# A change to a kernel

A Trainium2 kernel in raw Bass. Each change is traced through the code before it is run; then its result is given, and at the end why.

## The inputs

From the reference program:

~~~python
D_MODEL = 1024
BATCH = 1
SEQ = 1024
DEPTH = 1
MIX_WIDTH = D_MODEL
ATTN_HEADS = 8
HEAD_DIM = 64
ATTN_WIDTH = ATTN_HEADS * HEAD_DIM
CONV_WIDTH = MIX_WIDTH - ATTN_WIDTH
CONV_KERNEL = 31
IN_COLS = 3 * ATTN_WIDTH + 2 * CONV_WIDTH
Q_BLOCK = 128
PEER_HEADS = 8
PEER_KEY_DIM = 128
PEER_HALF = PEER_KEY_DIM // 2
N_KEYS = 128
N_EXPERTS = N_KEYS * N_KEYS
PEER_TOPK = 16
PEER_CHUNK = 128
EPS = 1e-6
kernel_name = "hymba_sbattn_conformer_peer"
_drawn_inputs = setup_inputs
def setup_inputs(seed: int = 0) -> dict:
    key = jax.random.key(seed)
    ks = jax.random.split(key, 16)
    f32 = jnp.float32
    n = lambda k, shape, s: (jax.random.normal(k, shape, f32) * s)
    gain = lambda k, shape: 1.0 + 0.01 * jax.random.normal(k, shape, f32)
    return {
        "x": jax.random.normal(ks[0], (BATCH, SEQ, D_MODEL), f32),
        "norm_mix_g": gain(ks[1], (DEPTH, D_MODEL)),
        "w_in": n(ks[2], (DEPTH, D_MODEL, IN_COLS), D_MODEL ** -0.5),
        "q_norm_g": gain(ks[3], (DEPTH, HEAD_DIM)),
        "k_norm_g": gain(ks[4], (DEPTH, HEAD_DIM)),
        "attn_out_g": gain(ks[5], (DEPTH, ATTN_WIDTH)),
        "conv_w": n(ks[6], (DEPTH, CONV_KERNEL, CONV_WIDTH), CONV_KERNEL ** -0.5),
        "conv_b": n(ks[7], (DEPTH, CONV_WIDTH), 0.01),
        "conv_ln_g": gain(ks[8], (DEPTH, CONV_WIDTH)),
        "conv_ln_b": n(ks[9], (DEPTH, CONV_WIDTH), 0.01),
        "w_out": n(ks[10], (DEPTH, MIX_WIDTH, D_MODEL), MIX_WIDTH ** -0.5),
        "norm_ffn_g": gain(ks[11], (DEPTH, D_MODEL)),
        "peer_wq": n(ks[12], (DEPTH, D_MODEL, PEER_HEADS * PEER_KEY_DIM), D_MODEL ** -0.5),
        "peer_k1": n(ks[13], (DEPTH, PEER_HEADS, N_KEYS, PEER_HALF), PEER_HALF ** -0.5),
        "peer_k2": n(ks[14], (DEPTH, PEER_HEADS, N_KEYS, PEER_HALF), PEER_HALF ** -0.5),
        "peer_u": n(jax.random.fold_in(ks[15], 0), (DEPTH, N_EXPERTS, D_MODEL), D_MODEL ** -0.5),
        "peer_v": n(jax.random.fold_in(ks[15], 1), (DEPTH, N_EXPERTS, D_MODEL), PEER_HEADS ** -0.5),
    }
def setup_inputs(seed=0):
    import zlib
    import numpy as np
    out = dict(_drawn_inputs(seed))
    spreads = {}
    factors = {'norm_mix_g': 3.718,
     'q_norm_g': 6.516,
     'k_norm_g': 7.229,
     'attn_out_g': 23.767,
     'conv_b': 13.901,
     'conv_ln_g': 33.823,
     'conv_ln_b': 34.447,
     'norm_ffn_g': 21.361}
    for name, (base, spread) in spreads.items():
        noise = np.random.default_rng([zlib.crc32(name.encode()), seed]).standard_normal(out[name].shape)
        drawn = base * np.exp(spread * noise) if base else spread * noise
        out[name] = __import__('jax').numpy.asarray(drawn.astype(out[name].dtype))
    for name, factor in factors.items():
        out[name] = (out[name] * factor).astype(out[name].dtype)
    return out
~~~

## The kernel

This version passes the check below. Parts that the changes do not touch are left out, as marked.

~~~python
import numpy as np
import concourse.bass as bass
from concourse import mybir
F32 = mybir.dt.float32
BF16 = mybir.dt.bfloat16
I32 = mybir.dt.int32
U32 = mybir.dt.uint32
ALU = mybir.AluOpType
ACT = mybir.ActivationFunctionType
AXX = mybir.AxisListType.X
P = 128
SEQ, D = 1024, 1024
CHUNKS = SEQ // P
KT_D = D // P
HEADS, HD = 8, 64
AW = HEADS * HD
CW = D - AW
# ... lines 18 to 22 left out
BANK = 512
# ... lines 24 to 59 left out
def hold(eng, sem, value, passed):
    eng.wait_ge(sem, value)
    eng.sem_inc(passed, 1)
def later(i):
    return not isinstance(i, int) or i > 0
# ... lines 65 to 74 left out
def build(nc, x, norm_mix_g, w_in, q_norm_g, k_norm_g, attn_out_g, conv_w, conv_b, conv_ln_g,
# ... lines 76 to 81 left out
    vals = keep.tile("vals", [P, CHUNKS, AW], F32)
    keys_bd = keep.tile("keys_bd", [P, PH, 2 * NKEYS], F32)
    NVEC = KT_D + 4 * CB + 2
# ... lines 85 to 87 left out
    w_kept = keep.tile("w_kept", [P, KT_D, D], F32)
    actT = keep.tile("actT", [P, KT_D, P], F32)
# ... lines 90 to 92 left out
    h_res = keep.tile("h_res", [P, D], F32)
    g_ffn = keep.tile("g_ffn", [P, D], F32)
    hn_next = keep.tile("hn_next", [P, D], F32)
# ... lines 96 to 100 left out
    attT = late.tile("attT", [P, CHUNKS, P], F32)
# ... lines 102 to 107 left out
    assert late.at - keep.at <= 2 * KT_D * BANK * 4
    wo_sb = late.tile("wo_sb", [P, KT_D, D], F32)
    g_mix = vec[:, 0:KT_D]
    g_attn = vec[:, KT_D:KT_D + AB]
    b_conv = vec[:, KT_D + AB:KT_D + 2 * AB]
    g_ln = vec[:, KT_D + 2 * AB:KT_D + 3 * AB]
    b_ln = vec[:, KT_D + 3 * AB:KT_D + 4 * AB]
    g_q = vec[:, NVEC - 2:NVEC - 1]
    g_k = vec[:, NVEC - 1:NVEC]
    qT_spill = nc.dram_tensor("qT_spill", [CHUNKS, P, AW], F32, kind="Internal").ap()
    hT_spill = nc.dram_tensor("hT_spill", [P, CB, HALO + SEQ], F32, kind="Internal").ap()
    psum = nc.alloc_psum_tensor("psum", [P, 8, BANK], F32)
# ... lines 120 to 186 left out
    S.index8 = nc.alloc_semaphore("index8")
    S.replaced = nc.alloc_semaphore("replaced")
    S.top16 = nc.alloc_semaphore("top16")
    S.index16 = nc.alloc_semaphore("index16")
    S.top_floated = nc.alloc_semaphore("top_floated")
    S.cand_done = nc.alloc_semaphore("cand_done")
    S.best8 = nc.alloc_semaphore("best8")
    S.bindex8 = nc.alloc_semaphore("bindex8")
    S.breplaced = nc.alloc_semaphore("breplaced")
    S.best16 = nc.alloc_semaphore("best16")
    S.bindex16 = nc.alloc_semaphore("bindex16")
    S.split = nc.alloc_semaphore("split")
    S.split_f = nc.alloc_semaphore("split_f")
    S.matched = nc.alloc_semaphore("matched")
    S.picked = nc.alloc_semaphore("picked")
    S.looked = nc.alloc_semaphore("looked")
    S.experts_done = nc.alloc_semaphore("experts_done")
    S.g_shifted = nc.alloc_semaphore("g_shifted")
    S.g_exped = nc.alloc_semaphore("g_exped")
    S.g_summed = nc.alloc_semaphore("g_summed")
    S.g_recip = nc.alloc_semaphore("g_recip")
    S.gates_done = nc.alloc_semaphore("gates_done")
    S.taken = nc.alloc_semaphore("taken")
    S.experts_live = nc.alloc_semaphore("experts_live")
    S.gates_live = nc.alloc_semaphore("gates_live")
    S.dve_passed = nc.alloc_semaphore("dve_passed")
    phase0(nc, S, keep.at, psum, ident, ident_b, mask_band, kT, vals, keys_bd, w_kept, wo_sb, actT, qT,
           conv_in, acc, vec, iota16, taps, g_mix, g_attn, b_conv, g_ln, b_ln, g_q, g_k, qT_spill,
           hT_spill, x, norm_mix_g, w_in, q_norm_g, k_norm_g, attn_out_g, conv_w, conv_b, conv_ln_g,
           conv_ln_b, w_out, norm_ffn_g, peer_wq, peer_k1, peer_k2)
    phase1(nc, S, late.at, psum, ident, ident_b, mask_band, kT, vals, keys_bd, w_kept, wo_sb, actT, qT,
           conv_in, acc, iota16, taps, g_attn, b_conv, g_ln, b_ln, qT_spill, hT_spill, x,
           w_out, peer_u, peer_v, out)
def phase0(nc, S, base, psum, ident, ident_b, mask_band, kT, vals, keys_bd, w_kept, wo_sb, actT, qT,
           conv_in, acc, vec, iota16, taps, g_mix, g_attn, b_conv, g_ln, b_ln, g_q, g_k, qT_spill,
           hT_spill, x, norm_mix_g, w_in, q_norm_g, k_norm_g, attn_out_g, conv_w, conv_b, conv_ln_g,
           conv_ln_b, w_out, norm_ffn_g, peer_wq, peer_k1, peer_k2):
    m = Map(nc, base)
    GROUPS = COLS // BANK
    Q, K, V, A, G = range(GROUPS)
    ORDER = (Q, K, A, G, V)
    w_sb = m.tile("w_sb", [P, GROUPS, KT_D, BANK], F32)
    x_in = m.tile("x_in", [P, D], F32)
    xn = m.tile("xn", [P, D], F32)
    xnT = m.tile("xnT", [P, KT_D, P], F32)
    squares = m.tile("squares", [P, 2 * AW], F32)
    qn, kn = squares[:, 0:AW], squares[:, AW:]
    qT_out = m.tile("qT_out", [P, AW], F32)
    sig = m.tile("sig", [P, CW], F32)
    glu = m.tile("glu", [P, CW], F32)
    hT_out = m.tile("hT_out", [P, CB, P], F32)
    before = m.tile("before", [P, CB, HALO], F32)
    rows = m.tile("rows", [P, P], F32)
    taps_row = m.tile("taps_row", [TAPS, CW], F32)
    keys = S.h_res[:, :].rearrange("p (h a d) -> p h a d", h=PH, a=2)
    x_stat = m.tile("x_stat", [P, 4], F32)
    qk_stat = m.tile("qk_stat", [P, 4, 2 * HEADS], F32)
    soft = S.hn_next
    relu_attT = S.h_res
    bn = m.tile("first_bn", [P, 6], F32)
    ln_stat = m.tile("first_ln_stat", [P, 8], F32)
    assert m.at <= nc.sbuf_usable_end
    NVEC = vec.shape[1]
    ps = [psum[:, b, :] for b in (0, 1, 0, 4, 1)]
    z_ps = psum[:, 2:4, :].rearrange("p b n -> p (b n)")
    X, Y = psum[:, 2, :], psum[:, 3, :]
    tA, tB, tC = psum[:, 5, :], psum[:, 6, :], psum[:, 7, :]
    sem = nc.alloc_semaphore
    small_in, w_loaded = sem("small_in"), [sem(f"w_loaded{g}") for g in range(GROUPS)]
    x_loaded, consts, zeroed, setup_T, setup_copied = (
        sem("x_loaded"), sem("consts"), sem("zeroed"), sem("setup_T"), sem("setup_copied"))
    x_squared, x_meaned, x_rooted, x_recip, x_normed = (
        sem("x_squared"), sem("x_meaned"), sem("x_rooted"), sem("x_recip"), sem("x_normed"))
    xT_ready, xT_copied = sem("xT_ready"), sem("xT_copied")
    projected = [sem(f"projected{g}") for g in range(GROUPS)]
    qk_squared, qk_summed, qk_meaned, qk_rooted, qk_recip, q_normed, k_normed = (
        sem("qk_squared"), sem("qk_summed"), sem("qk_meaned"), sem("qk_rooted"), sem("qk_recip"),
        sem("q_normed"), sem("k_normed"))
    qT_ready, kT_ready, hT_ready = sem("qT_ready"), sem("kT_ready"), sem("hT_ready")
    qT_copied, kT_copied, hT_copied, v_copied = (
        sem("qT_copied"), sem("kT_copied"), sem("hT_copied"), sem("v_copied"))
    gated, glu_done = sem("gated"), sem("glu_done")
    qT_stored, hT_stored, zeros_stored = sem("qT_stored"), sem("hT_stored"), sem("zeros_stored")
    keys_in, keys_T, keys_copied = sem("keys_in"), sem("keys_T"), sem("keys_copied")
    NSMALL = 8
    PENULT, LAST = CHUNKS - 2, CHUNKS - 1
    xT = lambda i: x_in[:, :].rearrange("p (k t) -> p k t", t=P) if isinstance(i, int) and i == LAST else xnT
    o_norm, cn = soft[:, 0:AW], soft[:, AW:]
    TAPS_EARLY = TAPS // 2
    def block_of(a):
        n = a % 2 * (HEADS // 2) + a // 2
        return slice(n * P, (n + 1) * P)
    with nc.Block() as block:
        @block.sync
        def _(sp):
            sp.dma_start(x_in[:, :], x[0, 0:P, :]).then_inc(x_loaded, 16)
            r = 0
            for v, n in ((norm_mix_g, KT_D), (attn_out_g, AB), (conv_b, CB), (conv_ln_g, CB),
                         (conv_ln_b, CB)):
                sp.dma_start(rows[r:r + n, :], v[0, :].rearrange("(n p) -> n p", p=P)).then_inc(small_in, 16)
                r += n
            for v in (q_norm_g, k_norm_g):
                sp.dma_start(rows[r:r + 1, :].rearrange("o (two d) -> o two d", two=2),
                             v[0:1, :].unsqueeze(1).to_broadcast([1, 2, HD])).then_inc(small_in, 16)
# ... lines 291 to 298 stand in the diff
                sp.wait_ge(x_normed, i + 1)
                sp.dma_start(x_in[:, :], x[0, bass.ds((i + 1) * P, P), :]).then_inc(x_loaded, 16)
            def store_q(i):
                sp.wait_ge(qT_copied, i + 1)
                sp.dma_start(qT_spill[bass.ds(i, 1), :, :].rearrange("o p n -> (o p) n"),
                             qT_out[:, :]).then_inc(qT_stored, 16)
            def store_h(i):
                sp.wait_ge(hT_copied, i + 1)
                sp.dma_start(hT_spill[:, :, bass.ds(i * P + HALO, P)], hT_out[:, :, :]).then_inc(hT_stored, 16)
            next_x(0)
            sp.wait_ge(zeroed, 6)
            sp.dma_start(hT_spill[:, :, 0:HALO], before[:, :, :]).then_inc(zeros_stored, 16)
            store_q(0)
            store_h(0)
            sp.wait_ge(qT_stored, 16)
            sp.dma_start(qT[:, :, :].rearrange("p b t -> p (b t)"), qT_spill[0]).then_inc(S.q_in, 16)
            sp.wait_ge(zeros_stored, 16)
            sp.wait_ge(hT_stored, 16)
            sp.dma_start(conv_in[:, :, :], hT_spill[:, :, 0:HALO + P]).then_inc(S.c_in, 16)
            sp.dma_start(w_kept[:, :, :], w_out[0].rearrange("(k p) n -> p k n", p=P)).then_inc(S.wo_loaded, 16)
            sp.dma_start(S.g_ffn[:, :], norm_ffn_g[0:1, :].to_broadcast([P, D])).then_inc(S.g_loaded, 16)
            with sp.Fori(1, CHUNKS - 3) as i:
                next_x(i)
                store_q(i)
                store_h(i)
            next_x(CHUNKS - 3)
            sp.wait_ge(S.attended, HEADS)
            sp.dma_start(S.h_res[:, :], x[0, 0:P, :]).then_inc(S.x_in, 16)
            store_q(CHUNKS - 3)
            store_h(CHUNKS - 3)
            next_x(PENULT)
            sp.wait_ge(S.mixed, 1)
            sp.dma_start(w_kept[:, :, :], peer_wq[0].rearrange("(k p) n -> p k n", p=P)).then_inc(S.wq_loaded, 16)
            store_q(PENULT)
            store_h(PENULT)
            store_q(LAST)
            sp.wait_ge(projected[V], CHUNKS)
            sp.dma_start(wo_sb[:, :, :], w_out[0].rearrange("(k p) n -> p k n", p=P)).then_inc(S.wo_loaded, 16)
            store_h(LAST)
            sp.wait_ge(qT_stored, 16 * CHUNKS)
            sp.wait_ge(hT_stored, 16 * CHUNKS)
        @block.gpsimd
        def _(pool):
            nc.gpsimd.memset(ident[:, :], 0.0).then_inc(zeroed, 1)
            nc.gpsimd.memset(mask_band[:, :], 0.0).then_inc(zeroed, 1)
            pool.wait_ge(zeroed, 2)
            nc.gpsimd.affine_select(out=ident[:, :], in_=ident[:, :], compare_op=ALU.not_equal, fill=1.0,
                                    base=0, pattern=[[-1, P]], channel_multiplier=1).then_inc(consts, 1)
            nc.gpsimd.affine_select(out=mask_band[:, :], in_=mask_band[:, :], compare_op=ALU.is_gt, fill=NEG,
                                    base=MASK_SPAN, pattern=[[-1, MASK_SPAN + SEQ]],
                                    channel_multiplier=1).then_inc(consts, 1)
            nc.gpsimd.iota(iota16[:, :], pattern=[[1, TOPK]], base=0, channel_multiplier=0,
                           allow_small_or_imprecise_dtypes=True).then_inc(consts, 1)
            pool.wait_ge(consts, 3)
            nc.gpsimd.tensor_copy(ident_b[:, :], ident[:, :]).then_inc(consts, 1)
            nc.gpsimd.memset(kT[:, :, :], 0.0).then_inc(zeroed, 1)
            nc.gpsimd.memset(vals[:, :, :], 0.0).then_inc(zeroed, 1)
            nc.gpsimd.memset(keys_bd[:, :, :], 0.0).then_inc(zeroed, 1)
            nc.gpsimd.memset(before[:, :, :], 0.0).then_inc(zeroed, 1)
        @block.tensor
        def _(pe):
            pe.wait_ge(consts, 4)
            pe.wait_ge(small_in, 16 * NSMALL)
            nc.tensor.transpose(tC[:, 0:NVEC], rows[0:NVEC, :], ident[0:NVEC, 0:NVEC])
            for c in range(CB):
                last = nc.tensor.transpose(tC[:, P + c * 32:P + c * 32 + TAPS],
                                           taps_row[:, c * P:(c + 1) * P], ident[0:TAPS, 0:TAPS])
            last.then_inc(setup_T, 1)
            def transpose_keys():
                pe.wait_ge(keys_in, 32)
                for h in range(PH):
                    last = nc.tensor.transpose((X, Y)[h // 4][:, (h % 4) * P:(h % 4 + 1) * P],
                                               keys[:, h, :, :].rearrange("p a d -> p (a d)"), ident[:, :])
                last.then_inc(keys_T, 1)
            def transpose_x(i):
                pe.wait_ge(x_normed, i + 1)
                if not isinstance(i, int) or i:
                    pe.wait_ge(qT_copied, i)
                    pe.wait_ge(kT_copied, i)
                for k in range(KT_D):
                    last = nc.tensor.transpose((tA, tB)[k // 4][:, (k % 4) * P:(k % 4 + 1) * P],
                                               xn[:, k * P:(k + 1) * P], ident[:, :])
                    if k % 4 == 3:
                        last.then_inc(xT_ready, 1)
            def project(i, g):
                if isinstance(i, int) and i == 0:
                    pe.wait_ge(w_loaded[g], 16)
                if isinstance(i, int) and i >= PENULT:
                    pe.wait_ge(*{Q: (q_normed, i) if i == LAST else (v_copied, i),
                                 K: (k_normed, i) if i == LAST else (gated, i),
                                 A: (glu_done, i),
                                 G: (gated, i) if i == LAST else (k_normed, LAST + 1),
                                 V: (v_copied, i) if i == LAST else (q_normed, LAST + 1)}[g])
                elif g == V:
                    pe.wait_ge(q_normed, i + 1)
                elif g == G:
                    pe.wait_ge(k_normed, i + 1)
# ... lines 396 to 401 stand in the diff
                                            start=k == 0, stop=k == KT_D - 1)
                last.then_inc(projected[g], 1)
            def transpose_qk(i):
                pe.wait_ge(xT_copied, KT_D * (i + 1))
                pe.wait_ge(q_normed, i + 1)
                for b in range(AB):
                    last = nc.tensor.transpose(tA[:, b * P:(b + 1) * P], qn[:, b * P:(b + 1) * P], ident[:, :])
                last.then_inc(qT_ready, 1)
                pe.wait_ge(k_normed, i + 1)
                for b in range(AB):
                    last = nc.tensor.transpose(tB[:, b * P:(b + 1) * P], kn[:, b * P:(b + 1) * P], ident[:, :])
                last.then_inc(kT_ready, 1)
            def transpose_glu(i):
                pe.wait_ge(setup_copied, 2)
                if not isinstance(i, int) or i:
                    pe.wait_ge(hT_copied, i)
                pe.wait_ge(glu_done, i + 1)
                for c in range(CB):
                    last = nc.tensor.transpose(tC[:, c * P:(c + 1) * P], glu[:, c * P:(c + 1) * P], ident[:, :])
                last.then_inc(hT_ready, 1)
            def first_scores():
                pe.wait_ge(S.q_in, 16)
                pe.wait_ge(keys_copied, 4)
                for a in range(HEADS):
                    lo = HD * (a % 2)
                    nc.tensor.matmul(z_ps[:, block_of(a)], qT[lo:lo + HD, a // 2, :],
                                     kT[lo:lo + HD, a // 2, 0:P], start=True, stop=False)
                    last = nc.tensor.matmul(z_ps[:, block_of(a)], ident_b[:, :],
                                            mask_band[:, MASK_SPAN:MASK_SPAN + P], start=False, stop=True)
                last.then_inc(S.z_ready, HEADS)
            def first_transpose_weights():
                pe.wait_ge(S.att_done, HEADS)
                for a in range(HEADS):
                    last = nc.tensor.transpose(z_ps[:, a * P:(a + 1) * P], soft[:, a * P:(a + 1) * P], ident[:, :])
                last.then_inc(S.att_T, 2 * HEADS)
            def first_attend():
                pe.wait_ge(S.att_copied, 2 * HEADS)
                pe.wait_ge(hT_copied, CHUNKS - 3)
                for a in range(HEADS):
                    last = nc.tensor.matmul(tC[:, a * HD:(a + 1) * HD], relu_attT[:, block_of(a)],
                                            vals[:, 0, a * HD:(a + 1) * HD], start=True, stop=True)
                last.then_inc(S.attended, HEADS)
            def first_transpose_conv():
                pe.wait_ge(S.tapped, TAPS * CB)
                for c in range(CB):
                    last = nc.tensor.transpose(X[:, c * P:(c + 1) * P], acc[:, c, :], ident[:, :])
                last.then_inc(S.conv_T, 1)
            def first_transpose_o():
                pe.wait_ge(S.o_normed, 1)
                for b in range(AB):
                    last = nc.tensor.transpose(Y[:, b * P:(b + 1) * P], o_norm[:, b * P:(b + 1) * P], ident[:, :])
                last.then_inc(S.o_T, 1)
            def first_transpose_conv_back():
                pe.wait_ge(S.cn_done, 1)
                for c in range(CB):
                    last = nc.tensor.transpose(tC[:, c * P:(c + 1) * P], cn[:, c * P:(c + 1) * P], ident[:, :])
                last.then_inc(S.cT_ready, 1)
            mix, transpose_h, query, score_keys = tensor_front(nc, pe, S, (z_ps, z_ps), w_kept, w_kept)
            def mix_first():
                for n in range(MIX_SLOTS):
                    mix(0, n)
            def query_first():
                for n in range(QUERY_SLOTS):
                    query(0, n)
                score_keys(0, 0)
                score_keys(0, 1)
            def score_first():
                score_keys(0, 2)
                score_keys(0, 3)
            def chunk(i, between={}):
                for g in ORDER:
                    project(i, g)
                    if g in between:
                        between[g]()
                    if g == G:
                        transpose_qk(i)
                if isinstance(i, int) and i == CHUNKS - 3:
                    pe.wait_ge(S.swished, CB)
                transpose_x(i + 1)
                transpose_glu(i)
            transpose_x(0)
            chunk(0)
            transpose_keys()
            with pe.Fori(1, CHUNKS - 4) as i:
# ... lines 486 to 493 stand in the diff
            transpose_qk(PENULT)
            transpose_x(LAST)
            project(LAST, Q)
            transpose_h(0)
            project(LAST, K)
            query_first()
            project(PENULT, A)
            score_first()
            project(PENULT, G)
            project(PENULT, V)
            transpose_glu(PENULT)
            transpose_qk(LAST)
            for g in (A, V, G):
                project(LAST, g)
            transpose_glu(LAST)
        @block.scalar
        def _(act):
            def square_x(i):
                act.wait_ge(x_loaded, 16 * (i + 1))
                if not isinstance(i, int) or i:
                    act.wait_ge(xT_ready, 2 * i)
                    act.wait_ge(x_meaned, i)
                nc.scalar.activation(xn[:, :], x_in[:, :], ACT.Square, accum_out=x_stat[:, 0:1]).then_inc(x_squared, 1)
            def root_x(i):
                act.wait_ge(x_meaned, i + 1)
                if not isinstance(i, int) or i:
                    act.wait_ge(x_recip, i)
                nc.scalar.activation(x_stat[:, 2:3], x_stat[:, 1:2], ACT.Sqrt).then_inc(x_rooted, 1)
            def copy_xT(i):
                act.wait_ge(setup_copied, 2)
                if isinstance(i, int) and i == LAST:
                    act.wait_ge(x_normed, i + 1)
                elif not isinstance(i, int) or i:
                    act.wait_ge(projected[V], i)
                for k in range(KT_D):
                    if k % 4 == 0:
                        act.wait_ge(xT_ready, 2 * i + k // 4 + 1)
                    nc.scalar.activation(xT(i)[:, k, :], (tA, tB)[k // 4][:, (k % 4) * P:(k % 4 + 1) * P],
                                         ACT.Copy, scale=g_mix[:, k:k + 1]).then_inc(xT_copied, 1)
            def square_qk(i):
                if not isinstance(i, int) or i:
                    act.wait_ge(kT_ready, i)
                for n, g in enumerate((Q, K)):
                    act.wait_ge(projected[g], i + 1)
                    nc.scalar.activation(squares[:, n * AW:(n + 1) * AW], ps[g], ACT.Square).then_inc(qk_squared, 1)
            def gate(i):
                act.wait_ge(projected[G], i + 1)
                if not isinstance(i, int) or i:
                    act.wait_ge(glu_done, i)
                nc.scalar.activation(sig[:, :], ps[G], ACT.Sigmoid).then_inc(gated, 1)
            def root_qk(i):
                act.wait_ge(qk_meaned, 2 * (i + 1))
                if not isinstance(i, int) or i:
                    act.wait_ge(qk_recip, i)
                nc.scalar.activation(qk_stat[:, 2, :], qk_stat[:, 1, :], ACT.Sqrt).then_inc(qk_rooted, 1)
            def copy_v(i):
                act.wait_ge(projected[V], i + 1)
                act.wait_ge(zeroed, 6)
                nc.scalar.activation(vals[:, bass.ds(i, 1), :].rearrange("p o n -> p (o n)"), ps[V],
                                     ACT.Copy).then_inc(v_copied, 1)
            def copy_qk(i):
                act.wait_ge(qT_ready, i + 1)
                if not isinstance(i, int) or i:
                    act.wait_ge(qT_stored, 16 * i)
                nc.scalar.activation(qT_out[:, :], tA, ACT.Copy, scale=g_q).then_inc(qT_copied, 1)
                act.wait_ge(kT_ready, i + 1)
                act.wait_ge(zeroed, 6)
                nc.scalar.activation(kT[:, :, bass.ds(i * P, P)], tB.rearrange("p (b t) -> p b t", b=AB),
                                     ACT.Copy, scale=g_k).then_inc(kT_copied, 1)
            def copy_glu(i):
                act.wait_ge(hT_ready, i + 1)
                if not isinstance(i, int) or i:
                    act.wait_ge(hT_stored, 16 * i)
                nc.scalar.activation(hT_out[:, :, :], tC.rearrange("p (b t) -> p b t", b=CB),
                                     ACT.Copy).then_inc(hT_copied, 1)
            def first_soften():
                act.wait_ge(S.z_ready, HEADS)
                nc.scalar.activation(soft[:, :], z_ps, ACT.Abs).then_inc(S.abs_done, HEADS)
                nc.scalar.activation(relu_attT[:, :], z_ps, ACT.Relu).then_inc(S.relu_done, HEADS)
                act.wait_ge(S.abs_done, HEADS)
# ... lines 574 to 604 left out
            def chunk(i, before_squares=(), before_gate=(), after_roots=()):
                for piece in before_squares:
                    piece()
                square_qk(i)
                root_qk(i)
                for piece in before_gate:
                    piece()
                gate(i)
                copy_qk(i)
                square_x(i + 1)
                root_x(i + 1)
                for piece in after_roots:
                    piece()
                copy_v(i)
                copy_xT(i + 1)
                copy_glu(i)
# ... lines 621 to 624 left out
            chunk(0)
            with act.Fori(1, CHUNKS - 4) as i:
                chunk(i)
            chunk(CHUNKS - 4, before_squares=(first_soften,), before_gate=(first_weigh,),
                  after_roots=(first_copy_weights,))
            chunk(CHUNKS - 3, before_squares=(first_rms,), before_gate=(first_root_ln, first_copy_o),
# ... lines 631 to 652 left out
        def _(dve):
            def norm_x(i):
                dve.wait_ge(x_squared, i + 1)
                if not isinstance(i, int) or i:
                    dve.wait_ge(x_rooted, i)
                nc.vector.tensor_scalar(x_stat[:, 1:2], x_stat[:, 0:1], 1.0 / D, EPS, ALU.mult, ALU.add).then_inc(x_meaned, 1)
                dve.wait_ge(x_rooted, i + 1)
                if not isinstance(i, int) or i:
# ... lines 661 to 664 left out
            def norm_qk(i):
                dve.wait_ge(qk_squared, 2 * (i + 1))
                if not isinstance(i, int) or i:
# ... lines 668 to 671 left out
                if not isinstance(i, int) or i:
# ... lines 673 to 677 left out
            def scale_qk(i):
                dve.wait_ge(qk_rooted, i + 1)
                if not isinstance(i, int) or i:
# ... lines 681 to 683 left out
                for n, (g, to, done, used) in enumerate(((Q, qn, q_normed, qT_ready), (K, kn, k_normed, kT_ready))):
                    if not isinstance(i, int) or i:
# ... lines 686 to 690 left out
            def glu_(i):
                dve.wait_ge(gated, i + 1)
                dve.wait_ge(projected[A], i + 1)
                if not isinstance(i, int) or i:
                    dve.wait_ge(hT_ready, i)
                nc.vector.tensor_tensor(glu[:, :], ps[A], sig[:, :], ALU.mult).then_inc(glu_done, 1)
# ... lines 697 to 743 left out
            def chunk(i, after_scale=()):
                norm_qk(i)
                scale_qk(i)
                for piece in after_scale:
                    piece()
                glu_(i)
                norm_x(i + 1)
# ... lines 751 to 754 left out
            chunk(0)
# ... lines 756 to 763 left out
            with dve.Fori(1, CHUNKS - 4) as i:
                chunk(i)
# ... lines 766 to 768 left out
            chunk(CHUNKS - 4)
# ... lines 770 to 772 left out
            chunk(CHUNKS - 3, after_scale=(first_ln,))
# ... lines 774 to 795 left out
def tensor_front(nc, pe, S, z, wo_sb, wq_sb):
    def mix(f, n):
# ... lines 798 to 802 left out
        total = 2 * KT_D
        for m in range(total * n // MIX_SLOTS, total * (n + 1) // MIX_SLOTS):
            j, k = m // KT_D, m % KT_D
            product = nc.tensor.matmul(z[0][:, j * BANK:(j + 1) * BANK], S.actT[:, k, :],
                                       wo_sb[:, k, j * BANK:(j + 1) * BANK], start=k == 0, stop=k == KT_D - 1)
            if m == total - 1:
                product.then_inc(S.mixed, 1)
    def transpose_h(f):
        pe.wait_ge(S.h_normed, f + 1)
        for k in range(KT_D):
# ... lines 813 to 815 left out
    def query(f, n):
# ... lines 817 to 820 left out
        total = PH * KT_D
        for m in range(total * n // QUERY_SLOTS, total * (n + 1) // QUERY_SLOTS):
            h, k = m // KT_D, m % KT_D
            product = nc.tensor.matmul(z[0][:, h * P:(h + 1) * P], wq_sb[:, k, h * P:(h + 1) * P],
                                       S.actT[:, k, :], start=k == 0, stop=k == KT_D - 1)
# ... lines 826 to 837 left out
def scalar_front(nc, act, S, z):
# ... lines 839 to 850 left out
    def copy_h(f):
        act.wait_ge(S.mixed, f + 1)
        for j in range(2):
            act.wait_ge(S.h_T, 2 * f + j + 1)
            nc.scalar.activation(S.actT[:, 4 * j:4 * j + 4, :],
                                 z[1][:, j * BANK:(j + 1) * BANK].rearrange("p (b t) -> p b t", t=P),
# ... lines 857 to 865 left out
def vector_front(nc, dve, S, z):
# ... lines 867 to 877 left out
    def mean_h(f):
# ... lines 879 to 881 left out
        nc.vector.tensor_scalar(S.stat[:, 5:6], S.stat[:, 4:5], 1.0 / D, EPS, ALU.mult, ALU.add).then_inc(S.h_meaned, 1)
# ... lines 883 to 920 left out
    parts = S.attT[:, 4:6, :].rearrange("p b t -> p (b t)")
# ... lines 922 to 962 left out
    def split_positions(f):
# ... lines 964 to 968 left out
        nc.vector.tensor_copy(parts, parts_i).then_inc(S.split_f, 1)
    def look_up(f, n):
# ... lines 971 to 975 left out
        nc.vector.tensor_tensor(
            grid, spread(parts[:, half * ROWS + 4 * j * TOPK:], [[TOPK, 4], [1, TOPK], [0, TOPK]]),
# ... lines 978 to 1002 left out
def phase1(nc, S, base, psum, ident, ident_b, mask_band, kT, vals, keys_bd, w_kept, wo_sb, actT, qT,
# ... lines 1004 to 1006 left out
    ring = {kind: m.tile(f"ring_{kind}", [P, RING, D], F32) for kind in "uv"}
    hn = m.tile("hn", [P, D], F32)
    y_out = m.tile("y_out", [P, D], F32)
# ... lines 1010 to 1024 left out
    sem = nc.alloc_semaphore
    y_stored = sem("y_stored")
    TAP_OPS = TAPS * CB
    row_in = {kind: [sem(f"{kind}_in{n}") for n in range(RING)] for kind in "uv"}
    dotted, gelued, weighted, diagonal, y_begun, row_added, y_copied = (
        sem("dotted"), sem("gelued"), sem("weighted"), sem("diagonal"), sem("y_begun"),
        sem("row_added"), sem("y_copied"))
    pool_passed = sem("pool_passed")
    HALF_ROWS = TOPK // 2
    side_added = sem("side_added")
    SIDE = [e for e in range(ROWS - LAG, ROWS) if e % RING == RING - 1]
    y_side = S.hn_next
    pe_rows = lambda e: ROWS * (CHUNKS - 1) + e + 1 - len([t for t in SIDE if t <= e])
    SPANS = ((0, 1, P), (1, 2, 2 * P), (2, 3, 4 * P), (3, CHUNKS, SEQ))
    def over_chunks(eng, step):
# ... lines 1040 to 1046 left out
        step(CHUNKS - 1, None, 0)
    with nc.Block() as block:
        @block.sync
        def _(sp):
# ... lines 1051 to 1068 left out
            store(CHUNKS - 1)
            sp.wait_ge(y_stored, 16 * CHUNKS)
        @block.gpsimd
        def _(pool):
# ... lines 1073 to 1084 left out
            def gather(kind, c, e):
                if kind == "v" and isinstance(c, int) and c == CHUNKS - 1 and e >= ROWS - LAG:
# ... lines 1087 to 1095 left out
            def tail():
                for e in range(ROWS - LAG, ROWS):
                    gather("v", CHUNKS - 1, e)
# ... lines 1099 to 1101 left out
        def _(pe):
            mix, transpose_h, query, score_keys = tensor_front(nc, pe, S, z_ps, wo_sb, w_kept)
            def scores(f, a, keys):
# ... lines 1105 to 1114 left out
                for s in range(0, keys, BANK):
                    n = min(BANK, keys - s)
# ... lines 1117 to 1150 left out
            def transpose_conv_back(f):
                pe.wait_ge(S.cn_done, f + 1)
                for c in range(CB):
                    last = nc.tensor.transpose(z_ps[1][:, BANK + c * P:BANK + (c + 1) * P], cn[:, c * P:(c + 1) * P],
# ... lines 1155 to 1162 left out
            def begin_y(c):
# ... lines 1164 to 1166 left out
                for j in range(2):
                    last = nc.tensor.matmul(y_ps[:, j * BANK:(j + 1) * BANK], ident[:, :],
                                            S.h_res[:, j * BANK:(j + 1) * BANK], start=True, stop=False)
                last.then_inc(y_begun, 1)
            def add_row(c, e):
# ... lines 1172 to 1174 left out
                is_last = isinstance(c, int) and c == CHUNKS - 1
                for j in range(2):
                    last = nc.tensor.matmul(y_ps[:, j * BANK:(j + 1) * BANK], diag[:, e % TOPK, :],
                                            ring["v"][:, e % RING, j * BANK:(j + 1) * BANK], start=False,
# ... lines 1179 to 1214 left out
            for e in range(ROWS - LAG, ROWS):
                if e not in SIDE:
                    add_row(CHUNKS - 1, e)
        @block.scalar
        def _(act):
# ... lines 1220 to 1272 left out
            def swish(f):
# ... lines 1274 to 1276 left out
                for c in range(CB):
                    nc.scalar.activation(actT[:, AB + c, :], z_ps[1][:, BANK + c * P:BANK + (c + 1) * P], ACT.Silu,
# ... lines 1279 to 1332 left out
            gelu(CHUNKS - 1, PH - 1)
        @block.vector
        def _(dve):
# ... lines 1336 to 1432 left out
            def spread_weights(c, e):
                dve.wait_ge(weighted, PH * c + e // TOPK + 1)
                if isinstance(c, int) and c == CHUNKS - 1 and e == ROWS - HALF_ROWS:
# ... lines 1436 to 1442 left out
            def add_row_aside(n, e):
                row = ring["v"][:, e % RING, :]
                dve.wait_ge(row_in["v"][e % RING], 16 * (FILLS * (CHUNKS - 1) + e // RING + 1))
# ... lines 1446 to 1451 left out
            def end_y():
                dve.wait_ge(row_added, pe_rows(ROWS - 1))
                dve.wait_ge(side_added, len(SIDE))
                dve.wait_ge(y_stored, 16 * (CHUNKS - 1))
                nc.vector.tensor_tensor(y_out[:, :], y_ps, y_side[:, :], ALU.add).then_inc(y_copied, 1)
            def front(f, s, keys):
# ... lines 1458 to 1460 left out
                for t, at in enumerate(FIRST_TAP_SLOTS if isinstance(f, int) and f == 1 else TAP_SLOTS):
# ... lines 1462 to 1519 left out
            weigh_rows(CHUNKS - 1, PH - 1)
            spread_weights(CHUNKS - 1, ROWS - TOPK)
            for n, e in enumerate(SIDE):
                add_row_aside(n, e)
                if n == 0:
                    spread_weights(CHUNKS - 1, ROWS - HALF_ROWS)
            end_y()
_INS = ["x", "norm_mix_g", "w_in", "q_norm_g", "k_norm_g", "attn_out_g", "conv_w", "conv_b", "conv_ln_g",
        "conv_ln_b", "w_out", "norm_ffn_g", "peer_wq", "peer_k1", "peer_k2", "peer_u", "peer_v"]
def kernel(**inputs):
# ... lines 1530 to 1537 left out
    args.append(nc.dram_tensor("out_0", [1, SEQ, D], F32, kind="ExternalOutput").ap())
# ... lines 1539 to 1541 left out
~~~

## The check

Each version is built for the chip and then run in the instruction-level simulator with its race detector on. The run must end, and the outputs must be finite and agree with the reference within bounds. A version can fail by a data race, a semaphore race, a deadlock, NaN or inf, wrong values, a read of memory that it has not written, or a refusal by the build. The simulator fills memory that was never written with NaN and refuses most reads of bytes that still belong to an earlier tile.

## Change 1, to the kernel above

~~~diff
--- before.py
+++ after.py
@@ -291,8 +291,12 @@
                 r += 1
             sp.dma_start(taps_row[:, :], conv_w[0, :, :]).then_inc(small_in, 16)
             for g in ORDER:
-                sp.dma_start(w_sb[:, g, :, :], w_in[0, :, g * BANK:(g + 1) * BANK]
-                             .rearrange("(k p) n -> p k n", p=P)).then_inc(w_loaded[g], 16)
+                parts = 2 if g == Q else 1
+                for n in range(parts):
+                    k, rows_in = KT_D // parts, D // parts
+                    sp.dma_start(w_sb[:, g, n * k:(n + 1) * k, :],
+                                 w_in[0, n * rows_in:(n + 1) * rows_in, g * BANK:(g + 1) * BANK]
+                                 .rearrange("(k p) n -> p k n", p=P)).then_inc(w_loaded[g], 16)
             for n, k in enumerate((peer_k1, peer_k2)):
                 sp.dma_start(keys[:, :, n, :], k[0].rearrange("h n d -> n h d")).then_inc(keys_in, 16)
             def next_x(i):
@@ -396,6 +400,8 @@
                 elif not isinstance(i, int) or i:
                     pe.wait_ge(*{Q: (v_copied, i), K: (gated, i), A: (glu_done, i)}[g])
                 for k in range(KT_D):
+                    if isinstance(i, int) and i == 0 and g == Q and k == KT_D // 2:
+                        pe.wait_ge(w_loaded[g], 32)
                     if g == Q:
                         pe.wait_ge(xT_copied, KT_D * i + k + 1)
                     last = nc.tensor.matmul(ps[g], xT(i)[:, k, :], w_sb[:, g, k, :],
@@ -486,8 +492,7 @@
                 chunk(i)
             first_scores()
             chunk(CHUNKS - 4, {G: first_transpose_weights})
-            first_attend()
-            chunk(CHUNKS - 3, {K: first_transpose_conv, A: first_transpose_o, G: first_transpose_conv_back})
+            chunk(CHUNKS - 3, {Q: first_attend, K: first_transpose_conv, A: first_transpose_o, G: first_transpose_conv_back})
             project(PENULT, Q)
             project(PENULT, K)
             mix_first()
~~~

### Trace

1. Hunks in order.
 - Hunk 1 (SP queue): the load of `w_sb[:, Q]` becomes two DMAs, each incrementing `w_loaded[Q]` by 16. Groups K, A, G, V keep one DMA each.
 - Hunk 2 (PE, `project`): a wait `w_loaded[g] >= 32` is added at i = 0, g = Q, k = 4. The existing `pe.wait_ge(w_loaded[g], 16)` stays before k = 0.
 - Hunk 3 (PE): `first_attend()` moves from before `chunk(5)` to just after `project(5, Q)`. It touches bank 7 (`tC`), `relu_attT` (= `S.h_res`), `vals` and `S.attended`.

2. Shapes in hunk 1. For g = Q, `parts` = 2, `k` = 4, `rows_in` = 512.
 - n = 0: destination `w_sb[:, 0, 0:4, :]`, source rows 0:512, columns 0:512, rearranged to [128, 4, 512].
 - n = 1: destination `w_sb[:, 0, 4:8, :]`, source rows 512:1024. Row 512 + 128j + p lands at k = 4 + j, partition p, which is where the single DMA put it.
 - For the other groups `parts` = 1, `k` = 8, `rows_in` = 1024, the old transfer.
 - The name `k` is rebound by `for n, k in enumerate((peer_k1, peer_k2))`, and the printed helpers `next_x`, `store_q` and `store_h` do not use it. Addresses are right and the destinations are disjoint.

3. Descriptor count: each half has 128 partitions times 4 runs of 2 KiB, far under 65,535 per engine. Nothing for the build to refuse here.

4. What does the wait at 16 prove? ORDER begins with Q, so SP issues half 0 and half 1 back to back, with no `sp.wait_ge` between them. Both add to `w_loaded[0]`.
 - Each DMA has 128 partitions as its slowest dimension, so 16 engines each post +1 when their own share has landed.
 - Half 0 gives 16 unit increments and half 1 gives another 16, total 32.
 - PE runs `pe.wait_ge(w_loaded[g], 16)` and then the matmuls for k = 0..3, which read `w_sb[:, 0, 0:4, :]`.

5. Can 16 be reached without all of half 0? The Trainium skill's DMA page says that two DMAs in flight sharing one semaphore let a wait for the first one's count pass early, because the later one's early engine completions fill it, and that completion is not FIFO per issuing engine. Suppose engines 0 to 14 finish half 0 (15 increments), engine 0 also finishes half 1 (1 more), and engine 15 lags on both. The value is 16, the wait passes, and engine 15's partitions 92 to 95 and 124 to 127 of `w_sb[:, 0, 0:4, :]` may still be missing.

6. Does some other wait order the read behind half 0? Before k = 0, `project(0, Q)` has `xT_copied >= 1`.
 - That rests on `xT_ready`, `x_normed`, `setup_copied` and, through PE, `small_in >= 128` and `consts >= 4`.
 - The small loads were issued before the weights, each on its own semaphore, and the x load uses `x_loaded`. None of these says that a weight DMA has landed.
 - The new `>= 32` wait is complete: 32 is the total, so k = 4..7 are covered. It comes after the matmuls k = 0..3 have been issued, so it cannot protect them.

7. Does the passing code contain the same shape, making it harmless?
 - `small_in` has several DMAs in flight, but PE waits for `16 * NSMALL` = 128. The printed increments are 5 + 2 + 1 = 8 DMAs, so this is the total.
 - `keys_in` has two, waited at 32, the total.
 - `x_loaded` is waited at 16(i+1), but `next_x(i)` waits `x_normed >= i + 1` first, so load i has already been consumed before load i + 1 is issued.
 - `qT_stored`: the copy that leads to store i is behind `act.wait_ge(qT_stored, 16 * i)`, so only one store is in flight. `hT_stored` has the same guard in `copy_glu`.
 - `w_loaded` had one DMA per semaphore.
 Thus each printed intermediate DMA count is protected by serialisation, or the wait is for the total. The Q split is the first exception: a wait for 16 that increments of either of two unordered DMAs can meet.

8. Hunk 3, liveness. In chunk 5, `project(5, Q)` waits `v_copied >= 5` and `xT_copied` from 41 to 48.
 - `copy_v(4)` and `copy_xT(5)` are in ACT's `chunk(4)`, after `first_copy_weights`. That piece needs the PE transposes of `first_transpose_weights`, already issued in PE `chunk(4)`.
 - ACT's `chunk(5)` begins with `first_rms`, which may need `S.attended`; nothing `project(5, Q)` waits for comes after it.
 - SP's `next_x(5)` needs `x_normed >= 6`, from DVE `chunk(4)`'s `norm_x(5)`; its following wait `S.attended >= 8` does not feed `project(5, Q)`. No cycle is found in the printed lines; the bodies of `first_rms` and the DVE extra pieces are left out.

9. Hunk 3, memory. `project(5, Q)` writes bank 0 and `first_attend` writes bank 7, so they do not meet.
 - `first_attend` keeps `S.att_copied >= 16` and `hT_copied >= 5`; the latter covers `copy_glu(4)` reading `tC`.
 - `vals[:, 0, :]` was written by `copy_v(0)`, and PE's `v_copied` waits have long covered it.
 - The next writer of `S.h_res` is the SP DMA behind `S.attended >= 8`, whose increment stays on the last matmul. The next PE writer of `tC` is `transpose_glu(5)` or `first_transpose_conv_back`, both later in the chunk, with their waits unchanged. `first_transpose_conv` at K and `first_transpose_o` at A still follow `first_attend`. Moving the call by one projection keeps this order.

10. Weighing. The layout of the split, the 32 wait and the move of `first_attend` hold. The fault is the wait at 16 on `w_loaded[0]` while both halves are in flight. It is structural, present on every schedule, and it is met in the very first projection. The resulting possible read of unlanded `w_sb` bytes (a data race, or NaN) is a consequence of that ambiguous wait, so a detector that checks which increments can satisfy a wait should report the semaphore first. The forecast is a semaphore race.

Verdict before the run: it fails with a semaphore race (chance of passing: 6 in 100).

### Result

The version failed with a semaphore race.

~~~text
SemaphoreRace: PE (I-223) waits for semaphore $174 w_loaded0 >= 16, which can be met by SP (I-108) (incremented it to 16) and also by SP (I-109) (incremented it to 32): on hardware the wait may pass after either.
~~~

## Trying a fix

Step 5 found this fault: I-108 and I-109 are the two Q halves, both adding 16 to `w_loaded0`, and PE's I-223 is the wait at 16. A repair can give each half its own count. Waiting for 32 first would discard the split, so the second half gets its own semaphore.

~~~diff
--- before.py
+++ after.py
@@ -254,4 +254,5 @@
     sem = nc.alloc_semaphore
     small_in, w_loaded = sem("small_in"), [sem(f"w_loaded{g}") for g in range(GROUPS)]
+    w_rest = sem("w_rest")
     x_loaded, consts, zeroed, setup_T, setup_copied = (
         sem("x_loaded"), sem("consts"), sem("zeroed"), sem("setup_T"), sem("setup_copied"))
@@ -297,5 +298,5 @@
                     sp.dma_start(w_sb[:, g, n * k:(n + 1) * k, :],
                                  w_in[0, n * rows_in:(n + 1) * rows_in, g * BANK:(g + 1) * BANK]
-                                 .rearrange("(k p) n -> p k n", p=P)).then_inc(w_loaded[g], 16)
+                                 .rearrange("(k p) n -> p k n", p=P)).then_inc(w_rest if n else w_loaded[g], 16)
             for n, k in enumerate((peer_k1, peer_k2)):
                 sp.dma_start(keys[:, :, n, :], k[0].rearrange("h n d -> n h d")).then_inc(keys_in, 16)
@@ -402,5 +403,5 @@
                 for k in range(KT_D):
                     if isinstance(i, int) and i == 0 and g == Q and k == KT_D // 2:
-                        pe.wait_ge(w_loaded[g], 32)
+                        pe.wait_ge(w_rest, 16)
                     if g == Q:
                         pe.wait_ge(xT_copied, KT_D * i + k + 1)
~~~

Each of `w_loaded0` and `w_rest` now receives one DMA's 16, so either wait proves that its own half has landed. K, A, G and V have `n` = 0 only and keep their counts. The risks are one more semaphore against the limit, whose full use is not printed, and a fault of the moved `first_attend` that the early stop hid. Its waits and bank order hold in the printed lines, so a pass is likely. Chance of passing: 90 in 100.

The patched version passed the check.

The run confirms that one count per half closes the race and that the moved `first_attend` raises no fault in the simulator; the patched version was not run on a chip. The hunks were run only together, so none is proven alone. The patch cures the fault, adds no wait and gives up nothing of the change. Its price is one semaphore; the build accepted it, which settles the forecast's doubt about the limit.

## Why change 1 failed

A wait must not be satisfiable by different increments that nothing orders. A chip could be harmed too, depending on timing (not run): by the Trainium skill's DMA page a later DMA's early completions can fill an earlier one's count, so the first matmuls could read weights that have not landed on some partitions; in the example of step 5 these are the eight that engine 15 writes. Before the change, each weight group had a single DMA, so the wait was for the total.

The trace in hindsight. The forecast was right, for the real cause. Steps 4 and 5 decided it, and they hold. Step 6 says the small loads were "each on its own semaphore"; in fact eight of them share `small_in`, waited at 16 * 8 = 128, as step 7 itself counts. The finding is unaffected. Step 8 rested partly on left-out bodies, `first_copy_weights` and `first_rms` among them. The patched version keeps the moved `first_attend`, so the simulator shows no deadlock or race there, and accepts the split addresses; the chip's behaviour there is not run.

To carry over. When one DMA is split into several that raise the same semaphore, check every wait below the new total. It is safe if each DMA that it does not count is issued only after that wait is met, or only after the DMAs that it counts have completed. Otherwise wait for the total, or give the parts semaphores of their own.
